# A change to a kernel

A Trainium2 kernel in raw Bass. Each change is traced through the code before it is run; then its result is given, and at the end why.

## The inputs

From the reference program:

~~~python
D_MODEL = 2048
BATCH = 1
SEQ = 256
DEPTH = 2
N_A_LAYERS = DEPTH // 2
N_B_LAYERS = DEPTH - N_A_LAYERS
RWKV_HEAD = 64
RWKV_HEADS = D_MODEL // RWKV_HEAD
D_DECAY_LORA = max(32, int(round(1.8 * D_MODEL ** 0.5 / 32)) * 32)
D_AAA_LORA = max(32, int(round(1.8 * D_MODEL ** 0.5 / 32)) * 32)
D_GATE_LORA = max(32, int(round(0.6 * D_MODEL ** 0.8 / 32)) * 32)
GN_EPS = 64e-5
MOBA_HEAD_DIM = 128
MOBA_HEADS = D_MODEL // MOBA_HEAD_DIM
MOBA_BLOCK = 256
MOBA_TOPK = 3
MOBA_Q_CHUNK = 32
NEG = -1e30
D_FF = ((8 * D_MODEL // 3 + 255) // 256) * 256
ALPHA = (2 * DEPTH) ** 0.25
BETA = (8 * DEPTH) ** -0.25
LN_EPS = 1e-5
kernel_name = "yoco_rwkv7_moba_deepnorm"
_drawn_inputs = setup_inputs
def setup_inputs(seed: int = 0) -> dict:
    key = jax.random.key(seed)
    ks = iter(jax.random.split(key, 40))
    f32 = jnp.float32
    D, F, H, N = D_MODEL, D_FF, RWKV_HEADS, RWKV_HEAD
    A, Bn = N_A_LAYERS, N_B_LAYERS
    HD = MOBA_HEADS * MOBA_HEAD_DIM
    def dense(shape, fan_in, scale=1.0):
        return jax.random.normal(next(ks), shape, f32) * (scale * fan_in ** -0.5)
    def noise(shape, s):
        return jax.random.normal(next(ks), shape, f32) * s
    ratio = jnp.arange(D, dtype=f32) / (D - 1)
    w0_base = -6.0 + 5.0 * ratio ** 0.85 + 0.5
    return {
        "x": jax.random.normal(next(ks), (BATCH, SEQ, D), f32),
        "a_mix": jax.random.uniform(next(ks), (A, 6, D), f32, 0.1, 0.9),
        "a_w_r": dense((A, D, D), D),
        "a_w_k": dense((A, D, D), D),
        "a_w_v": dense((A, D, D), D),
        "a_w_o": dense((A, D, D), D, BETA),
        "a_w0": w0_base[None, :] + noise((A, D), 0.1),
        "a_w1": dense((A, D, D_DECAY_LORA), D, 0.1),
        "a_w2": dense((A, D_DECAY_LORA, D), D_DECAY_LORA, 0.1),
        "a_a0": noise((A, D), 0.1),
        "a_a1": dense((A, D, D_AAA_LORA), D, 0.1),
        "a_a2": dense((A, D_AAA_LORA, D), D_AAA_LORA, 0.1),
        "a_g1": dense((A, D, D_GATE_LORA), D),
        "a_g2": dense((A, D_GATE_LORA, D), D_GATE_LORA),
        "a_k_k": 0.85 + noise((A, D), 0.02),
        "a_k_a": 1.0 + noise((A, D), 0.02),
        "a_r_k": -0.04 + noise((A, H, N), 0.02),
        "a_lnx_w": 1.0 + noise((A, D), 0.02),
        "a_lnx_b": noise((A, D), 0.02),
        "kv_w_k": dense((D, HD), D),
        "kv_w_v": dense((D, HD), D),
        "b_w_q": dense((Bn, D, HD), D),
        "b_w_o": dense((Bn, HD, D), HD, BETA),
        "ffn_w_gate": dense((DEPTH, D, F), D),
        "ffn_w_up": dense((DEPTH, D, F), D),
        "ffn_w_down": dense((DEPTH, F, D), F, BETA),
        "ln1_w": 1.0 + noise((DEPTH, D), 0.02),
        "ln1_b": noise((DEPTH, D), 0.02),
        "ln2_w": 1.0 + noise((DEPTH, D), 0.02),
        "ln2_b": noise((DEPTH, D), 0.02),
    }
def setup_inputs(seed=0):
    import zlib
    import numpy as np
    out = dict(_drawn_inputs(seed))
    spreads = {}
    factors = {'a_w1': 8.0,
     'a_w2': 8.0,
     'a_a0': 5.771,
     'a_a1': 8.0,
     'a_a2': 8.0,
     'a_k_k': 8.0,
     'a_k_a': 8.0,
     'a_r_k': 7.811,
     'a_lnx_w': 8.0,
     'a_lnx_b': 8.0}
    for name, (base, spread) in spreads.items():
        noise = np.random.default_rng([zlib.crc32(name.encode()), seed]).standard_normal(out[name].shape)
        drawn = base * np.exp(spread * noise) if base else spread * noise
        out[name] = __import__('jax').numpy.asarray(drawn.astype(out[name].dtype))
    for name, factor in factors.items():
        out[name] = (out[name] * factor).astype(out[name].dtype)
    return out
~~~

## The kernel

This version passes the check below. Parts that the changes do not touch are left out, as marked.

~~~python
from contextlib import ExitStack
import numpy as np
import concourse.bass as bass
from concourse import mybir
F32 = mybir.dt.float32
F32R = mybir.dt.float32r
ALU = mybir.AluOpType
ACT = mybir.ActivationFunctionType
AX = mybir.AxisListType
P = 128
D = 2048
T = 256
TT = T // P
KT = D // P
NB = 512
NJ = D // NB
FF = 5632
FT = FF // P
FB = FF // NB
KC = 2
RING = 4
PLAIN = 3
SOLID = 2
FK = 4
FU = FK * 2
CJ = KT // KC
CF = FT // KC
# ... lines 28 to 33 left out
EARLY = GROUPS // 2
# ... lines 35 to 88 left out
PH = {}
_c = _j = 0
for _name, _jobs, _per in (("proj", 10, CJ), ("wo", NJ, CJ), ("up0", 2 * FB, CJ), ("down0", NJ, CF), ("kvq", 12, CJ),
                           ("ao", NJ, CJ), ("up1", 2 * FB, CJ), ("down1", NJ, CF)):
    assert _c % RING == 0 and _j % 2 == 0
    PH[_name] = (_c, _j)
    _c += _jobs * _per - (WHOLE if _name == "wo" else 0)
    _j += _jobs
CHUNKS = _c
class Count:
# ... lines 99 to 105 left out
    def enter(self, i, per):
        self.start, self.per = self.n, per
        self.base = i * per + self.start
        self.n = 0
    def leave(self, trips):
        assert self.n == self.per, (self.n, self.per)
        self.base, self.n = 0, self.start + trips * self.per
def trunk(nc, x, rows, rwkv_rows, lora, w, consts, ln_rows, y):
    with ExitStack() as ctx:
        def sem(name):
            return ctx.enter_context(nc.semaphore(name))
        def sb(name, shape, dt=F32, stack=ctx):
            return stack.enter_context(nc.sbuf_tensor(name, shape, dt))
        stats = sb("stats", [P, TT, NJ, 6])
        mv = sb("mv", [P, TT, 2])
        var = sb("var", [P, TT])
        rstd = sb("rstd", [P, TT])
        small = sb("small", [P, 32])
        gsm = sb("gsm", [P, 5, 8])
        nsmall = sb("nsmall", [P, 48])
        idle = sb("idle", [P, 10])
        bsum = sb("bsum", [P, TT, 2 * PAIRS])
        asm = [sb(f"asm{n}", [P, 3, 2, 2]) for n in range(2)]
        pad_ring = sb("pad_ring", [P, 176])
        raw = sb("raw", [P, RING, KC, NB])
        with ExitStack() as early:
            rec2 = sb("rec2", [P, 8192], stack=early)
        whi = sb("whi", [P, RING, KC, NB], F32R)
        wlo = sb("wlo", [P, RING, KC, NB], F32R)
        with ExitStack() as early:
            a2t = sb("a2t", [P, 8192], stack=early)
        ahi = sb("ahi", [P, KT, T], F32R)
        alo = sb("alo", [P, KT, T], F32R)
        ident = sb("ident", [P, P])
        mixT = sb("mixT", [P, 6 * KT])
        lnT = sb("lnT", [P, 2 * 2 * 2 * KT])
        pad_big = sb("pad_big", [P, 32])
        with ExitStack() as early:
            big = sb("big", [P, 124 * 256], stack=early)
        common = sb("common", [P, 36 * 256])
        hThi = sb("hThi", [P, FT, T], F32R)
        hTlo = sb("hTlo", [P, FT, T], F32R)
        ps = ctx.enter_context(nc.psum_tensor("ps", [P, 8, NB], F32))
        def carve(base, at, *shape):
            n = int(np.prod(shape))
            v = base[:, at:at + n]
            if len(shape) == 1:
                return v
            names = "abcd"[:len(shape)]
            return v.rearrange(f"p ({' '.join(names)}) -> p {' '.join(names)}", **{q: n for q, n in zip(names[:-1], shape[:-1])})
        KB = 256
        K_ = carve(big, 0, TT, D)
        L_ = carve(big, 16 * KB, TT, D)
        hw = carve(big, 32 * KB, T)
        ha = carve(big, 33 * KB, T)
        hg = carve(big, 34 * KB, 2, T)
        mtmp = carve(big, 36 * KB, 2, KC, T)
        R_ = carve(big, 40 * KB, TT, D)
        KN_ = carve(big, 56 * KB, TT, D)
        A_ = carve(big, 72 * KB, TT, D)
        xT = carve(big, 88 * KB, KT, T + 1)
        V_ = carve(big, 88 * KB, TT, D)
        xxT = carve(big, 104 * KB + KB // 2, KT, T)
        LK = big[:, 16 * KB:96 * KB].rearrange("p (n x) -> p n x", n=2)
        rowsn = carve(big, 121 * KB, P)
        rowsl = carve(big, 122 * KB, P)
        xn = K_
        w1 = carve(big, 56 * KB, KT, LR)
        a1 = carve(big, 62 * KB, KT, LR)
        g1 = carve(big, 40 * KB, KT, LG)
        w2 = carve(big, 0, D)
        a2 = carve(big, 8 * KB, D)
        places = {"a2t": [a2t, 0, 28 * KB], "rec2": [rec2, 0, 8192]}
# ... lines 179 to 184 left out
        masks = carve(big, 121 * KB, C_CAP - C_TI)
# ... lines 186 to 195 left out
        MQ = tmp("a2t", 2, 3, P)
        S = tmp("a2t", 2, 3, CHUNK)
        PC = carve(pad_ring, 0, 3, 2, 4)
        y_sq = carve(big, 32 * KB, TT, 2 * P)
        parb, parw = carve(a2t, 28 * KB, 2, 2 * P), carve(a2t, 30 * KB, 2, 2 * P)
        g2p = [tmp("rec2", 2, 2 * P) for _ in range(3)]
        E = carve(big, 36 * KB, 2, TT, 2 * P)
        BH = (A_, K_)
# ... lines 204 to 209 stand in the diff
        hF = carve(a2t, KT * T, KT, T)
        gtmp = carve(common, 32 * KB, TT, NB)
        wb = carve(big, 40 * KB, 2, D)
        wb_last = carve(a2t, 0, 2, D)
        Kn = carve(big, 40 * KB, TT, D)
        Vn = carve(big, 56 * KB, TT, D)
        Qn = carve(big, 72 * KB, TT, D)
        okept = carve(big, 88 * KB, KEPT, 2, T)
        QKT = [carve(big, (100 + 4 * n) * KB, 2, 4 * P) for n in range(2)]
        Sm = [carve(big, (108 + 3 * n) * KB, 2, 3 * P) for n in range(2)]
        PT = [carve(big, (114 + 3 * n) * KB, 2, 3 * P) for n in range(2)]
        cap = carve(big, 120 * KB, 3 * P)
        raw_landed = [sem(f"raw_landed{s}") for s in range(RING)]
        hi_done, split_done, chunk_used = sem("hi_done"), sem("split_done"), sem("chunk_used")
        bank_free = [sem("bank_free0"), sem("bank_free1")]
# ... lines 225 to 233 left out
        masks_in, h0_in, wb_in, cap_in = (sem(n) for n in ("masks_in", "h0_in", "wb_in", "cap_in"))
# ... lines 235 to 258 left out
        y_out = sem("y_out")
        block = ctx.enter_context(nc.Block())
        @block.sync
        def _(sp):
            def chunk(c, s, src):
                if not isinstance(c, int) or c >= RING:
                    sp.wait_ge(split_done, c - (RING - 1))
                sp.dma_start(raw[:, s], src.rearrange("(k p) n -> p k n", p=P)).then_inc(raw_landed[s], 16)
            def stream(c0, mats, kt, col):
                for n, m in enumerate(mats):
                    for j in range(kt // KC):
                        c = n * (kt // KC) + j
                        chunk(c0 + c, c % RING, m[j * KC * P:(j + 1) * KC * P, col])
            def stream_first(c0, m):
                for ch in range(CJ):
                    if RING <= ch < RING + PLAIN:
                        sp.wait_ge(chunk_used, c0 + ch - RING + 1)
                    chunk(c0 + ch, ch % RING, m[ch * KC * P:(ch + 1) * KC * P, 0:NB])
            def blocks(c0, mats, kt, n, n0=0):
                per = len(mats) * kt // KC
                if per % RING:
                    with sp.Fori(0, n // 2) as i:
                        for b in range(2):
                            for j in range(kt // KC):
                                c = b * (kt // KC) + j
                                chunk(i * (2 * per) + (c0 + c), c % RING,
                                      mats[0][j * KC * P:(j + 1) * KC * P, bass.ds(i * (2 * NB) + (n0 + b) * NB, NB)])
                else:
                    with sp.Fori(0, n) as i:
                        stream(i * per + c0, mats, kt, bass.ds(i * NB + n0 * NB, NB))
            xv = x[0].rearrange("(t p) d -> p t d", p=P)
            for b in range(NJ):
                cs = slice(b * NB, (b + 1) * NB)
                sp.dma_start(xn[:, :, cs], xv[:, :, cs]).then_inc(x_in[b], 16)
            sp.wait_ge(wa1_in[1], 16)
            stream(0, [w["k"]], KT, slice(0, NB))
            for b in range(1, NJ):
                stream(b * CJ, [w["k"]], KT, slice(b * NB, (b + 1) * NB))
            blocks(PH["proj"][0] + NJ * CJ, [w["r"]], KT, NJ)
            blocks(PH["proj"][0] + 2 * NJ * CJ, [w["v"]], KT, SOLID)
            def load_g2(g):
                if g >= 3:
                    sp.wait_ge(gate_made, g - 2)
                sp.dma_start(g2p[g % 3], lora["g2"][:, g * 2 * P:(g + 1) * 2 * P].rearrange("(k p) n -> p k n", p=P)).then_inc(g2_in[g % 3], 16)
            for n in range(LATE * KT // FK):
                if n == RING:
                    sp.wait_ge(chunk_used, PH["wo"][0])
# ... lines 306 to 308 left out
                cs = slice((EARLY + n // (KT // FK)) * 2 * P, (EARLY + n // (KT // FK) + 1) * 2 * P)
                if n < RING:
                    sp.wait_ge(split_done, PH["wo"][0] - RING + n + 1)
                else:
                    sp.wait_ge(fill_used, n - RING + 1)
                sp.dma_start(rawf[:, s], w["v"][ch * FK * P:(ch + 1) * FK * P, cs].rearrange("(k p) n -> p k n", p=P)).then_inc(fill_landed[s], 16)
            for g in range(3, GROUPS):
                load_g2(g)
            for g in range(WHOLE):
                sp.wait_ge(fill_used, LATE * KT // FK - RING + g + 1)
                sp.dma_start(raw[:, g], w["o"][g * KC * P:(g + 1) * KC * P, 0:NB].rearrange("(k p) n -> p k n", p=P)).then_inc(fill_landed[g], 16)
            for e, (b, ch) in enumerate(ZOUT):
                if e < RING:
                    sp.wait_ge(w_used, e + 1)
                chunk(PH["wo"][0] + e, e % RING, w["o"][ch * KC * P:(ch + 1) * KC * P, b * NB:(b + 1) * NB])
            blocks(PH["wo"][0] + len(ZOUT), [w["o"]], KT, NJ - 2, 2)
            stream_first(PH["up0"][0], w["gate"][0])
            stream(PH["up0"][0] + CJ, [w["up"][0]], KT, slice(0, NB))
# ... lines 327 to 332 left out
            for e, (b, ch) in enumerate(OUT):
                chunk(PH["ao"][0] + e, e % RING, w["ao"][ch * KC * P:(ch + 1) * KC * P, b * NB:(b + 1) * NB])
            blocks(PH["ao"][0] + 2 * CJ, [w["ao"]], KT, NJ - 2, 2)
            stream_first(PH["up1"][0], w["gate"][1])
            stream(PH["up1"][0] + CJ, [w["up"][1]], KT, slice(0, NB))
            blocks(PH["up1"][0] + 2 * CJ, [w["gate"][1], w["up"][1]], KT, FB - 1, 1)
            blocks(PH["down1"][0], [w["down"][1]], FT, NJ)
            yv = y[0].rearrange("(t p) d -> p t d", p=P)
            for t in range(TT):
                for b in range(NJ):
                    cs = slice(b * NB, (b + 1) * NB)
                    sp.wait_ge(h_done, 3 * TT + t * NJ + b + 1)
                    sp.dma_start(yv[:, t, cs], H[:, t, cs]).then_inc(y_out, 16)
            sp.wait_ge(y_out, 16 * TT * NJ)
        @block.gpsimd
        def _(pool):
            xv = x[0].rearrange("(t p) d -> p t d", p=P)
            nc.gpsimd.memset(idle[:], 0.0).then_inc(idle_set, 1)
            pool.wait_ge(idle_set, 1)
            def wait_aside(k, ready, value):
                pool.wait_ge(ready, value)
                nc.gpsimd.tensor_tensor(idle[:, k:k + 1], idle[:, 0:1], idle[:, 0:1], ALU.mult)
            nc.gpsimd.dma_start(ident[:], consts[:, C_ID:C_ID + P]).then_inc(id_in, 16)
            nc.gpsimd.dma_start(rowsn[0:6 * KT], rows).then_inc(rows_in, 16)
# ... lines 357 to 370 left out
            for n in range(NJ):
                if n:
                    pool.wait_ge(nk_done, n)
                nc.gpsimd.dma_start(rk, rwkv_rows[2, n * NB:(n + 1) * NB].partition_broadcast(P)).then_inc(rk_in, 16)
# ... lines 375 to 388 left out
            def naturals(g):
                cs = slice(g * 2 * P, (g + 1) * 2 * P)
                Pi, Pn, Pe = E[:, 0], E[:, 1], L_[:, :, cs]
                pool.wait_ge(decay_done, g + 1)
                then(5, nc.gpsimd.tensor_tensor(Pe, Pe, Pi, ALU.mult))
                nc.gpsimd.tensor_tensor(KN_[:, :, cs], KN_[:, :, cs], Pe, ALU.mult)
                nc.gpsimd.tensor_tensor(R_[:, :, cs], R_[:, :, cs], Pi, ALU.mult)
                for m in BH:
                    last = nc.gpsimd.tensor_tensor(m[:, :, cs], m[:, :, cs], Pn, ALU.mult)
# ... lines 398 to 400 left out
            def bonus(g):
                cs = slice(g * 2 * P, (g + 1) * 2 * P)
                def heads(m):
                    return m[:, :, cs].rearrange("p t (h i) -> p t h i", i=HD)
# ... lines 405 to 408 left out
                nc.gpsimd.tensor_tensor(KN_[:, :, cs], KN_[:, :, cs], across(parb[:, g % 2]), ALU.add).then_inc(bonus_set, 1)
            def finish(g):
                yv, vv, gv = (m[:, :, g * 2 * P:(g + 1) * 2 * P] for m in (R_, KN_, L_))
# ... lines 412 to 414 left out
                then(4, nc.gpsimd.tensor_tensor(yv, yv, across(parw[:, g % 2]), ALU.mult))
                then(5, nc.gpsimd.tensor_tensor(yv, yv, vv, ALU.add))
                nc.gpsimd.tensor_tensor(yv, yv, gv, ALU.mult).then_inc(zz_done, 1)
            naturals(0)
            pool.wait_ge(chunk_used, PH["wo"][0])
# ... lines 420 to 441 left out
            nc.gpsimd.dma_start(H, xv).then_inc(h0_in, 16)
# ... lines 443 to 447 left out
            load_wb(1, chunk_used, PH["kvq"][0])
            nc.gpsimd.dma_start(cap, consts[:, C_CAP:C_END]).then_inc(cap_in, 16)
            load_wb(2, qk_tr, STEPS)
            pool.wait_ge(chunk_used, PH["down1"][0])
            nc.gpsimd.dma_start(wb_last, lnw(3)).then_inc(wb_in, 16)
# ... lines 453 to 455 left out
        def _(pe):
            mm, tr = nc.tensor.matmul, nc.tensor.transpose
            def chunk(c, ch, parity, kt, hi, lo):
                s = (ch + (CF * parity if kt == FT else 0)) % RING
                pe.wait_ge(split_done, c + (ch + 1))
                for k2 in range(KC):
                    k = ch * KC + k2
                    for t in range(TT):
                        o, tok = ps[:, 2 * parity + t, :], slice(t * P, (t + 1) * P)
                        mm(o, hi[:, k, tok], whi[:, s, k2, :], start=(k == 0), stop=False)
                        mm(o, hi[:, k, tok], wlo[:, s, k2, :], start=False, stop=False)
                        last = mm(o, lo[:, k, tok], whi[:, s, k2, :], start=False, stop=(k == kt - 1))
                last.then_inc(chunk_used, 1)
            def job(c, u, parity, kt, hi, lo):
                pe.wait_ge(bank_free[parity], u + 1)
                for ch in range(kt // KC):
# ... lines 472 to 491 stand in the diff
                        last.then_inc(tile_done, 1)
            def last_two(c, j, kt, hi, lo):
                job(c, j // 2, 0, kt, hi, lo)
                last_job(c + kt // KC, j // 2, kt, hi, lo)
            def first_job(c, u, ready, ready0):
                pe.wait_ge(bank_free[0], u + 1)
                for ch in range(CJ):
                    pe.wait_ge(ready, ready0 + ch + 1)
                    chunk(c, ch, 0, KT, ahi, alo)
            def jobs(c0, j0, n, kt, hi, lo):
                per = kt // KC
                with pe.Fori(0, n // 2) as i:
                    for b in range(2):
                        job(i * (2 * per) + (c0 + b * per), i + j0 // 2, b, kt, hi, lo)
# ... lines 506 to 509 left out
            for g in range(KT // KC):
                pe.wait_ge(x_in[g * KC * P // NB], 16)
                if g >= 4:
                    pe.wait_ge(xt_copied, g - 3)
                for k2 in range(KC):
                    for t in range(TT):
                        k = g * KC + k2
                        last = tr(ps[:, 4 + g % 4, k2 * T + t * P:k2 * T + (t + 1) * P], xn[:, t, k * P:(k + 1) * P], ident[:])
                last.then_inc(xt_made, 1)
            pe.wait_ge(xt_copied, KT // KC)
            for n, (m, buf) in enumerate(((w1, L_), (a1, A_))):
                pe.wait_ge(wa1_in[n], 16)
                mx = buf.rearrange("p t (k n) -> p (t k) n", n=T)
                for k in range(KT):
                    pe.wait_ge(lmix_done, n * KT + k + 1)
                    last = mm(ps[0:LR, 4 + n, 0:T], m[:, k, :], mx[:, k, :], start=(k == 0), stop=(k == KT - 1))
# ... lines 526 to 528 left out
            for k in range(KT):
                pe.wait_ge(lmix_done, 2 * KT + k + 1)
                for m in range(2):
                    last = mm(ps[:, 6 + m, 0:T], g1[:, k, m * P:(m + 1) * P], mx[:, k, :], start=(k == 0), stop=(k == KT - 1))
# ... lines 533 to 536 left out
            for n in range(2 * NJ):
# ... lines 538 to 540 left out
                for t in range(TT):
                    last = mm(ps[:, 4 + 2 * (n % 2) + t, :], h[0:LR + 1, t * P:(t + 1) * P],
                              m[0:LR + 1, (n % NJ) * NB:(n % NJ + 1) * NB], start=True, stop=True)
# ... lines 544 to 549 left out
            def decays(g):
                cs = slice(g * 2 * P, (g + 1) * 2 * P)
# ... lines 552 to 554 left out
                mm(ps[:, 4], tri_i, L_[:, :, cs], start=True, stop=True)
# ... lines 556 to 727 left out
            def out_parts(n):
                for _ in range(n):
                    g, k2, t = part[0] // 4, part[0] // 2 % 2, part[0] % 2
# ... lines 731 to 801 left out
            for b in range(2):
                pe.wait_ge(bank_free[b], 6)
# ... lines 804 to 836 left out
            def z_chunk(e):
                b, ch = ZOUT[e]
                if ch == 0:
                    pe.wait_ge(bank_free[b], j // 2 + 1)
                pe.wait_ge(z_tr_done, ZMADE[ch])
                pe.wait_ge(split_done, c + e + 1)
                for k2 in range(KC):
                    k = ch * KC + k2
                    for t in range(TT):
                        o, tok, s = ps[:, 2 * b + t, :], slice(t * P, (t + 1) * P), e % RING
# ... lines 847 to 849 left out
                last.then_inc(chunk_used, 1)
# ... lines 851 to 855 left out
            def normed_job(n, name):
# ... lines 857 to 865 left out
                def plain(t, ch):
                    tok = slice(t * P, (t + 1) * P)
                    pe.wait_ge(ln_aff, (n * TT + t) * NJ + ch // 2 + 1)
                    pe.wait_ge(raw_landed[ch], (c // RING + 1) * 16)
# ... lines 870 to 872 left out
                    if t:
                        last.then_inc(chunk_used, 1)
                for b in range(NJ):
                    turned(0, b)
                pe.wait_ge(bank_free[0], j // 2 + 1)
# ... lines 878 to 888 left out
            def ffn(layer):
                c0, j0 = PH[f"up{layer}"]
                u0 = layer * FB
                def h_transposes(i):
                    pe.wait_ge(bank_free[1], i + (j0 // 2 + 2 - u0))
# ... lines 894 to 905 left out
                pe.wait_ge(bank_free[0], j // 2 + 1)
# ... lines 907 to 919 left out
            def heads_tr(i):
                pe.wait_ge(bank_free[i // 2 % 2], (j + i // 2) // 2 + 2)
# ... lines 922 to 957 left out
            def out_chunk(e):
                b, ch = OUT[e]
                if ch == 0:
                    pe.wait_ge(bank_free[b], PH["ao"][1] // 2 + 1)
                pe.wait_ge(olo_set, ch + 1)
                pe.wait_ge(split_done, PH["ao"][0] + e + 1)
                for k2 in range(KC):
                    k = ch * KC + k2
                    for t in range(TT):
                        o, tok, s = ps[:, 2 * b + t, :], slice(t * P, (t + 1) * P), e % RING
# ... lines 968 to 970 left out
                last.then_inc(chunk_used, 1)
            def linear(p, n):
                b, ch = p // 2 + 1, p % 2 * 4 + n
                if ch == 0:
                    pe.wait_ge(bank_free[b % 2], (j + b) // 2 + 1)
# ... lines 976 to 1007 left out
        def _(act):
            A = nc.scalar.activation
            def split_hi(c, u, n):
                for ch in range(n):
                    s = (c + ch if isinstance(c, int) else ch) % RING
                    act.wait_ge(raw_landed[s], ((c + ch) // RING + 1 if isinstance(c, int) else u + ch // RING + 1) * 16)
                    if not isinstance(c, int) or c + ch >= RING:
                        act.wait_ge(chunk_used, c + (ch - RING + 1))
                    nc.scalar.copy(whi[:, s], raw[:, s]).then_inc(hi_done, 1)
            act.wait_ge(rows_made, 2)
            nc.scalar.copy(mixT[:], ps[:, 0, 0:6 * KT]).then_inc(bank_free[0], 1)
            nc.scalar.copy(lnT[:], ps[:, 2, 0:P]).then_inc(bank_free[1], 1)
            for g in range(KT // KC):
                act.wait_ge(xt_made, g + 1)
                nc.scalar.copy(xT[:, g * KC:(g + 1) * KC, 1:T + 1], ps[:, 4 + g % 4, :].rearrange("p (k t) -> p k t", k=KC)).then_inc(xt_copied, 1)
            split_hi(0, 0, RING)
            def operand_hi(n, g):
                act.wait_ge(mix_done, n * (KT // KC) + g + 1)
                nc.scalar.copy(ahi[:, g * KC:(g + 1) * KC], xxT[:, g * KC:(g + 1) * KC] if n == 2 else mtmp[:, g % 2]).then_inc(mixhi_done, 1)
# ... lines 1027 to 1029 left out
            nc.scalar.copy(ha[0:LR], ps[0:LR, 5, 0:T]).then_inc(lora1_copied, 1)
# ... lines 1031 to 1041 left out
            def project(c0, n, dst, col=0):
                with act.Fori(0, n // 2) as i:
                    for b in range(2):
                        split_hi(i * (2 * CJ) + (c0 + b * CJ + RING), i * (2 * CJ // RING) + (c0 + b * CJ + RING) // RING, CJ)
                        act.wait_ge(chunk_used, i * (2 * CJ) + (c0 + (b + 1) * CJ))
                        nc.scalar.copy(dst[:, :, bass.ds(i * (2 * NB) + (col + b * NB), NB)], ps[:, 2 * b:2 * b + 2, :]).then_inc(bank_free[b], 1)
            def decays(g):
# ... lines 1049 to 1056 left out
                cs = slice(g * 2 * P, (g + 1) * 2 * P)
                A(L_[:, :, cs], L_[:, :, cs], ACT.Exp, scale=DECAY).then_inc(decay_done, 1)
            def evacuate(c0, b, dst):
                act.wait_ge(chunk_used, c0 + (b + 1) * CJ)
                nc.scalar.copy(dst[:, :, b * NB:(b + 1) * NB], ps[:, 2 * (b % 2):2 * (b % 2) + 2, :]).then_inc(bank_free[b % 2], 1)
            def square(n):
                act.wait_ge(sq_asked, n + 1)
                A(ntmp, KN_[:, :, n * NB:(n + 1) * NB], ACT.Square).then_inc(sq_done, 1)
# ... lines 1065 to 1086 left out
            act.wait_ge(bank_free[0], 6)
            act.wait_ge(bank_free[1], 6)
            def turned(g, a):
# ... lines 1090 to 1095 left out
                nc.scalar.copy(BK[:, a], ps[:, 5 + 2 * a].rearrange("p (n t c) -> p n t c", n=2, t=TT)).then_inc(q["bkT_set"], 1)
# ... lines 1097 to 1099 left out
            def value_part(g, a):
# ... lines 1101 to 1104 left out
                (nc.scalar.copy(dst, src) if a else move(dst, src)).then_inc(q["av_set"], 1)
            def outer(g, l, aside=None):
                act.wait_ge(ixt_made, 5 * g + l)
                if l < 5:
                    nc.scalar.copy(XT[g % 2][:, 0], ps[:, 0, T:2 * T]).then_inc(xt_kept, 1)
# ... lines 1110 to 1113 left out
                else:
                    nc.scalar.copy(XT[g % 2][:, 0], ps[:, 0, T:2 * T])
                    nc.scalar.copy(XT[g % 2][:, 1], ps[:, 2, 0:T]).then_inc(ixt_set, 1)
            def keep(g):
                act.wait_ge(fill_used, (g - EARLY + 1) * (KT // FK))
                nc.scalar.copy(V_[:, :, g * 2 * P:(g + 1) * 2 * P], ps[:, 3, :].rearrange("p (t c) -> p t c", t=TT)).then_inc(fill_copied, 1)
# ... lines 1120 to 1125 left out
            def solutions(g, a):
# ... lines 1127 to 1129 left out
                (nc.scalar.copy(UHW[:, a], src) if a else move(UHW[:, a], src)).then_inc(q["uhw_set"], 1)
# ... lines 1131 to 1136 left out
            def keep_gate(g):
                act.wait_ge(gate_made, g + 1)
                nc.scalar.copy(L_[:, :, g * 2 * P:(g + 1) * 2 * P], ps[:, 3, :].rearrange("p (t c) -> p t c", t=TT)).then_inc(gate_kept, 1)
            def keep_zt(g, bank):
                act.wait_ge(z_tr, g + 1)
                nc.scalar.copy(zf[:, KC * g:KC * (g + 1)], ps[:, bank, :].rearrange("p (k t) -> p k t", k=KC)).then_inc(zt_kept, 1)
# ... lines 1143 to 1197 left out
            def z_hi(g, src):
# ... lines 1199 to 1201 left out
                nc.scalar.copy(ahi[:, k], src).then_inc(zhi_done, 1)
# ... lines 1203 to 1206 left out
            split_hi(c, 0, 1)
            split_hi(c + 1, 0, 1)
            squares(GROUPS - 1)
            z_hi(6, z_bank(6))
            split_hi(c + 2, 0, 1)
            for g in range(WHOLE):
                z_hi(g, zf[:, KC * g:KC * (g + 1)])
            split_hi(c + 3, 0, 10)
            z_hi(7, z_bank(5))
            split_hi(c + 13, 0, len(ZOUT) + (NJ - 2) * CJ - 13)
            def quiet_jobs(c0, n, kt):
                per = kt // KC
                with act.Fori(0, n // 2 - 1) as i:
                    split_hi(i * (2 * per) + (c0 + RING), i * (2 * per // RING) + (c0 + RING) // RING, 2 * per)
                c = c0 + (n - 2) * per + RING
                split_hi(c, c // RING, 2 * per - RING)
            def norm_affine(n, c0):
                def affine(t):
                    for b in range(NJ):
                        act.wait_ge(ln_tr, (n * TT + t) * NJ + b + 1)
                        for k2 in range(4):
                            k = 4 * b + k2
                            ins = A(hF[:, k, t * P:(t + 1) * P], ps[:, 4 + b, k2 * P:(k2 + 1) * P], ACT.Identity,
                                    scale=lnT[:, (n * 2) * KT + k:(n * 2) * KT + k + 1],
                                    bias=lnT[:, (n * 2 + 1) * KT + k:(n * 2 + 1) * KT + k + 1])
                            if t == 0 and k < PLAIN:
                                ins.then_inc(hi_done, 1)
                        ins.then_inc(ln_aff, 1)
                affine(0)
                act.wait_ge(raw_landed[PLAIN], (c0 // RING + 1) * 16)
# ... lines 1237 to 1242 stand in the diff
                def hidden_hi(i, f0):
                    act.wait_ge(h_tr, i + 1)
                    A(hThi[:, f0, :], ps[:, 4:6, :].rearrange("p a (k t) -> p (a k) t", k=2), ACT.Copy).then_inc(hhi_done, 1)
                split_hi(c0 + RING, c0 // RING + 1, CJ)
                act.wait_ge(chunk_used, c0 + CJ)
                A(gtmp, ps[:, 0:2, :], ACT.Silu).then_inc(bank_free[0], 1)
                split_hi(c0 + RING + CJ, c0 // RING + 1 + CJ // RING, CJ)
                act.wait_ge(h_done, (1 if layer == 0 else 3) * TT)
                with act.Fori(0, FB - 1) as i:
                    c = i * (2 * CJ) + (c0 + 2 * CJ)
                    u = i * (2 * CJ // RING) + (c0 + 2 * CJ) // RING
                    split_hi(c + RING, u + 1, CJ)
                    act.wait_ge(h_tr, i + (u0 + 1))
                    act.wait_ge(chunk_used, c + CJ)
                    A(gtmp, ps[:, 0:2, :], ACT.Silu).then_inc(bank_free[0], 1)
                    hidden_hi(i + u0, bass.ds(i * 4, 4))
                    split_hi(c + (RING + CJ), u + (1 + CJ // RING), CJ)
# ... lines 1260 to 1266 stand in the diff
            c = PH["kvq"][0]
            for b in range(2):
                split_hi(c + RING + b * CJ, (c + RING + b * CJ) // RING, CJ)
                if b == 0:
                    act.wait_ge(h_done, 2 * TT)
                act.wait_ge(chunk_used, c + (b + 1) * CJ)
                nc.scalar.copy(Kn[:, :, b * NB:(b + 1) * NB], ps[:, 2 * b:2 * b + 2, :]).then_inc(bank_free[b], 1)
            project(c + 2 * CJ, 2, Kn, 2 * NB)
            project(c + NJ * CJ, NJ, Vn)
            q0 = c + 2 * NJ * CJ
            def keep_q(b):
                act.wait_ge(chunk_used, q0 + (b + 1) * CJ)
                nc.scalar.copy(Qn[:, :, b * NB:(b + 1) * NB], ps[:, 2 * (b % 2):2 * (b % 2) + 2, :]).then_inc(bank_free[b % 2], 1)
# ... lines 1280 to 1286 left out
            def keep_pt(i):
                act.wait_ge(pt_made, i + 1)
                nc.scalar.copy(PT[i % 2], ps[:, 4:6, 0:3 * P]).then_inc(pt_set, 1)
            def keep_out(i):
                act.wait_ge(o_made, i + 1)
                if i < KEPT:
                    nc.scalar.copy(okept[:, i], ps[:, 6:8, 0:T]).then_inc(o_kept, 1)
                    return
                act.wait_ge(chunk_used, min(PH["ao"][0], PH["ao"][0] - CJ + i + 1))
                nc.scalar.copy(ahi[:, 2 * i:2 * i + 2], ps[:, 6:8, 0:T]).then_inc(ohi_set, 1)
            def hand_over(i):
                act.wait_ge(chunk_used, PH["ao"][0] - CJ + i + 1)
                nc.scalar.copy(ahi[:, 2 * i:2 * i + 2], okept[:, i]).then_inc(ohi_set, 1)
            A(nsmall[:, 0:1], rstd[:, 0:1], ACT.Exp)
            split_hi(q0 + RING, 0, CJ)
            keep_q(0)
            for p in range(STEPS):
# ... lines 1304 to 1306 left out
                split_hi(ahead, 0, 1)
                if p == 5:
                    hand_over(0)
                split_hi(ahead + 1, 0, 1)
# ... lines 1311 to 1314 left out
                split_hi(ahead + 2, 0, 1)
# ... lines 1316 to 1318 left out
                split_hi(ahead + 3, 0, 1)
                if p == 5:
                    hand_over(3)
                if p:
                    keep_out(p - 1)
            c = PH["ao"][0] + 8 + RING
            split_hi(c, 0, 2)
            keep_pt(STEPS - 1)
            split_hi(c + 2, 0, 1)
            keep_out(STEPS - 1)
# ... lines 1329 to 1334 stand in the diff
            step = Count(dve_step)
            def then(ins):
                step.up(ins)
                dve.wait_ge(dve_step, step.now())
            def rsqrt_seed(dst, src, t):
                I32 = mybir.dt.int32
                then(V.tensor_scalar(t.bitcast(I32), src.bitcast(I32), 1, None, ALU.logical_shift_right))
                then(V.tensor_scalar(dst.bitcast(I32), t.bitcast(I32), -1.0, float(0x5F3759DF), ALU.mult, ALU.add))
# ... lines 1343 to 1350 left out
            def split_lo(c, n, s0=0):
                for ch in range(n):
                    s = (s0 + ch) % RING
                    dve.wait_ge(hi_done, c + (ch + 1))
                    V.tensor_tensor(wlo[:, s], raw[:, s], whi[:, s].bitcast(F32), ALU.subtract).then_inc(split_done, 1)
# ... lines 1356 to 1358 left out
            for g in range(KT // KC):
                dve.wait_ge(xt_copied, g + 1)
                k = slice(g * KC, (g + 1) * KC)
                V.tensor_tensor(xxT[:, k], xT[:, k, 0:T], xT[:, k, 1:T + 1], ALU.subtract).then_inc(xx_done, 1)
            dve.wait_ge(xx_done, KT // KC)
            dve.wait_ge(bank_free[0], 1)
# ... lines 1365 to 1374 left out
            def mix(n, m, g):
                if n:
                    dve.wait_ge(chunk_used, n * NJ * CJ - CJ + g + 1)
                if n < 2 and (g >= 2 or n):
                    dve.wait_ge(act_ready, n * (KT // KC) + g - 1)
                for k2 in range(KC):
                    k = g * KC + k2
                    ins = mixed(xxT[:, k] if n == 2 else mtmp[:, g % 2, k2], m, k)
                ins.then_inc(mix_done, 1)
            def tail(n, g):
                dve.wait_ge(mixhi_done, n * (KT // KC) + g + 1)
                V.tensor_tensor(alo[:, g * KC:(g + 1) * KC], xxT[:, g * KC:(g + 1) * KC] if n == 2 else mtmp[:, g % 2],
                                ahi[:, g * KC:(g + 1) * KC].bitcast(F32), ALU.subtract).then_inc(act_ready, 1)
            def normalise(n, part):
                cs = slice(n * NB, (n + 1) * NB)
                kn, b_, k_ = (m[:, :, cs] for m in (KN_, A_, K_))
                k_k, k_a = (bcast_row(R_[:, j, cs]) for j in range(2))
# ... lines 1392 to 1397 left out
                if part == 0:
                    dve.wait_ge(bank_free[n % 2], 2 + n // 2)
# ... lines 1400 to 1416 left out
            def bonus(n):
                cs = slice(n * NB, (n + 1) * NB)
                dve.wait_ge(bank_free[n % 2], 4 + n // 2)
# ... lines 1420 to 1427 left out
            def quiet(c0, n, kt=KT):
                per = kt // KC
# ... lines 1430 to 1507 left out
            def group_norm(i, part):
                cs = slice(i * 2 * P, (i + 1) * 2 * P)
                yv = R_[:, :, cs]
# ... lines 1511 to 1519 left out
                elif part == 1:
                    V.tensor_tensor(heads(yv), heads(yv), per_head(gsm[:, 1]), ALU.subtract).then_inc(y_centred, 1)
# ... lines 1522 to 1531 left out
                else:
                    V.tensor_tensor(heads(yv), heads(yv), per_head(gsm[:, 3]), ALU.mult).then_inc(y_normed, 1)
            dve.wait_ge(chunk_used, PH["wo"][0])
# ... lines 1535 to 1584 left out
            def z_lo(g, src):
                k = slice(g * KC, (g + 1) * KC)
                dve.wait_ge(zhi_done, ZMADE[g])
                V.tensor_tensor(alo[:, k], src, ahi[:, k].bitcast(F32), ALU.subtract).then_inc(z_tr_done, 1)
            def z_bank(bank):
                return ps[:, bank, :].rearrange("p (k t) -> p k t", k=KC)
            def finish(g):
                yv, vv, gv = (m[:, :, g * 2 * P:(g + 1) * 2 * P] for m in (R_, KN_, L_))
                dve.wait_ge(parw_in[g % 2], 16 * (g // 2 + 1))
                dve.wait_ge(gate_kept, g + 1)
                then(V.tensor_tensor(yv, yv, bcast_row(parw[:, g % 2]), ALU.mult))
                then(V.tensor_tensor(yv, yv, vv, ALU.add))
                V.tensor_tensor(yv, yv, gv, ALU.mult).then_inc(last_z, 1)
# ... lines 1598 to 1616 left out
            def residual(c0, kt, n):
                per = kt // KC
                done = [c0 + (b + 1) * per for b in range(NJ)]
                if n in (0, 2):
                    order = (ZOUT, OUT)[n // 2]
                    done = [c0 + 1 + max(e for e, (b, _) in enumerate(order) if b == 0)] + [c0 + len(order) + m * per for m in range(3)]
                at = c0 + RING + {0: 9, 1: 1, 2: 2 * CJ - RING, 3: 1}[n]
                ends = [n + RING for n in done[:3]] + done[3:]
                if n in (0, 2):
                    ends[0] -= 1
# ... lines 1627 to 1634 stand in the diff
                    dve.wait_ge(chunk_used, done[b])
                    if b == 0 and n == 0:
                        dve.wait_ge(h0_in, 16)
                    cs = slice(b * NB, (b + 1) * NB)
                    V.scalar_tensor_tensor(out=Zn[:, :, cs], in0=H[:, :, cs], scalar=ALPHA, in1=ps[:, 2 * (b % 2):2 * (b % 2) + 2, :],
                                           op0=ALU.mult, op1=ALU.add).then_inc(bank_free[b % 2], 1)
                    dve.wait_ge(bank_free[b % 2], (c_jobs[n] + b) // 2 + 2)
                    for t in range(TT):
                        V.bn_stats(stats[:, t, b, :], Zn[:, t, cs])
            def last_block(c0, kt, n, t):
                c_next = c0 + NJ * kt // KC - (WHOLE if n == 0 else 0)
                cs = slice((NJ - 1) * NB, NJ * NB)
                if t == 0:
                    dve.wait_ge(tile_done, n + 1)
                else:
                    dve.wait_ge(chunk_used, c_next)
                ins = V.scalar_tensor_tensor(out=Zn[:, t, cs], in0=H[:, t, cs], scalar=ALPHA, in1=ps[:, 2 + t, :], op0=ALU.mult, op1=ALU.add)
                if t == 0 and c_next == CHUNKS:
                    then(ins)
                elif t == 0:
                    ins.then_inc(split_done, 1)
                    dve.wait_ge(split_done, c_next + 1)
                else:
                    ins.then_inc(bank_free[1], 1)
                    dve.wait_ge(bank_free[1], (c_jobs[n] + NJ - 1) // 2 + 2)
                then(V.bn_stats(stats[:, t, NJ - 1, :], Zn[:, t, cs]))
                then(V.bn_aggr(mv[:, t, :], stats[:, t]))
                I32 = mybir.dt.int32
                x, hx, y0, q = (m[:, t:t + 1] for m in (var, small[:, TT:2 * TT], rstd, small))
                ins = V.tensor_scalar(hx, mv[:, t, 1:2], LN_EPS, -0.5, ALU.add, ALU.mult)
                if c_next < CHUNKS:
                    ins.then_inc(split_done, 1)
# ... lines 1667 to 1672 left out
            def centred(t, b):
                cs = slice(b * NB, (b + 1) * NB)
                V.tensor_scalar(Zn[:, t, cs], Zn[:, t, cs], mv[:, t, 0:1], rstd[:, t:t + 1], ALU.subtract, ALU.mult).then_inc(xhat_done, 1)
            def split_act(n, g):
                dve.wait_ge(ln_aff, (n * TT + 1) * NJ + g // 2 + 1)
                k = slice(g * KC, (g + 1) * KC)
                then(V.tensor_copy(ahi[:, k], hF[:, k]))
                V.tensor_tensor(alo[:, k], hF[:, k], ahi[:, k].bitcast(F32), ALU.subtract).then_inc(ln_hi, 1)
            def norm(n, c_prev, kt, c0):
                for t in range(TT):
                    last_block(c_prev, kt, n, t)
# ... lines 1684 to 1690 left out
                dve.wait_ge(chunk_used, c0 + PLAIN)
                for g in range(PLAIN):
                    split_act(n, g)
            c_jobs = [PH["wo"][1], PH["down0"][1], PH["ao"][1], PH["down1"][1]]
            def natural(n, t, j):
                if j == 0:
                    dve.wait_ge(wb_in, (n + 1) * 16)
                    then(V.tensor_tensor(H[:, t], Zn[:, t], wb[:, 0], ALU.mult))
                else:
                    V.tensor_tensor(H[:, t], H[:, t], wb[:, 1], ALU.add).then_inc(h_done, 1)
# ... lines 1701 to 1709 left out
            def ffn(layer):
                c0, j0 = PH[f"up{layer}"]
                u0 = layer * FB
                def multiply(c_end, up_seen):
                    dve.wait_ge(bank_free[0], up_seen)
                    dve.wait_ge(chunk_used, c_end)
                    V.tensor_tensor(gtmp, gtmp, ps[:, 2:4, :], ALU.mult).then_inc(bank_free[1], 1)
                def hidden_lo(i, f0):
                    dve.wait_ge(hhi_done, i + 1)
                    V.tensor_tensor(hTlo[:, f0, :], ps[:, 4:6, :].rearrange("p a (k t) -> p (a k) t", k=2),
                                    hThi[:, f0, :].bitcast(F32), ALU.subtract).then_inc(hlo_done, 1)
# ... lines 1721 to 1762 left out
            def out_lo(i):
                dve.wait_ge(ohi_set, i + 1)
                V.tensor_tensor(alo[:, 2 * i:2 * i + 2], okept[:, i] if i < KEPT else ps[:, 6:8, 0:T],
                                ahi[:, 2 * i:2 * i + 2].bitcast(F32), ALU.subtract).then_inc(olo_set, 1)
# ... lines 1767 to 1794 left out
            residual(PH["down1"][0], FT, 3)
            dve.wait_ge(wb_in, 4 * 16)
            for t in range(TT):
                last_block(PH["down1"][0], FT, 3, t)
                for b in range(NJ):
                    cs = slice(b * NB, (b + 1) * NB)
                    V.scalar_tensor_tensor(out=Zn[:, t, cs], in0=Zn[:, t, cs], scalar=mv[:, t, 0:1], in1=wb_last[:, 0, cs],
                                           op0=ALU.subtract, op1=ALU.mult).then_inc(xhat_done, 1)
                for b in range(NJ):
                    cs = slice(b * NB, (b + 1) * NB)
                    dve.wait_ge(xhat_done, (3 * TT + t) * NJ + b + 1)
                    V.scalar_tensor_tensor(out=H[:, t, cs], in0=Zn[:, t, cs], scalar=rstd[:, t:t + 1], in1=wb_last[:, 1, cs],
                                           op0=ALU.mult, op1=ALU.add).then_inc(h_done, 1)
_OUT = ((1, T, D), "float32")
def kernel(**inputs):
    import concourse.bacc as bacc
    from concourse.bass_utils import run_bass_kernel_spmd as run
    nc = bacc.Bacc("TRN2", target_bir_lowering=False, num_devices=1)
    arrays = {}
    def give(name, a):
        a = np.ascontiguousarray(a)
        arrays[name] = a
        return nc.dram_tensor(name, a.shape, mybir.dt.from_np(a.dtype), kind="ExternalInput").ap()
# ... lines 1818 to 1820 left out
    rwkv_rows = give("rwkv_rows", np.stack([i["a_k_k"][0], i["a_k_a"][0], i["a_r_k"][0].reshape(D), i["a_lnx_w"][0], i["a_lnx_b"][0]]))
# ... lines 1822 to 1826 left out
    ln = give("ln_rows", np.stack([np.stack([np.stack([i[f"ln{n}_w"][l], i[f"ln{n}_b"][l]]) for n in (1, 2)]) for l in range(DEPTH)]))
# ... lines 1828 to 1831 left out
~~~

## The check

Each version is built for the chip and then run in the instruction-level simulator with its race detector on. The run must end, and the outputs must be finite and agree with the reference within bounds. A version can fail by a data race, a semaphore race, a deadlock, NaN or inf, wrong values, a read of memory that it has not written, or a refusal by the build. The simulator fills memory that was never written with NaN and refuses most reads of bytes that still belong to an earlier tile.

## Change 1, to the kernel above

~~~diff
--- before.py
+++ after.py
@@ -204,6 +204,7 @@
         rk = carve(big, 32 * KB, NB)
         ntmp = carve(big, 36 * KB, TT, NB)
         zf = carve(big, 104 * KB + KB // 2, WHOLE * KC, T)
+        held_hi, held_lo = (m.rearrange("p (s k m) t -> p s k (m t)", s=RING, k=KC) for m in (ahi, alo))
         rawf = raw[:].rearrange("p s k n -> p s (k n)").rearrange("p s (k n) -> p s k n", k=FK)
         H = carve(common, 0, TT, D)
         Zn = carve(common, 16 * KB, TT, D)
@@ -472,20 +473,22 @@
                     chunk(c, ch, parity, kt, hi, lo)
             def last_job(c, u, kt, hi, lo):
                 per = kt // KC
+                held = 2 * RING if c + per == CHUNKS else RING
                 pe.wait_ge(bank_free[1], u + 1)
-                for ch in range(per - RING):
+                for ch in range(per - held):
                     chunk(c, ch, 1, kt, hi, lo)
                 for t in range(TT):
                     tok = slice(t * P, (t + 1) * P)
-                    for ch in range(per - RING, per):
+                    for ch in range(per - held, per):
                         s = (ch + (CF if kt == FT else 0)) % RING
+                        wh, wl = (held_hi, held_lo) if ch < per - RING else (whi, wlo)
                         if t == 0:
                             pe.wait_ge(split_done, c + ch + 1)
                         for k2 in range(KC):
                             k = ch * KC + k2
-                            mm(ps[:, 2 + t, :], hi[:, k, tok], whi[:, s, k2, :], start=False, stop=False)
-                            mm(ps[:, 2 + t, :], hi[:, k, tok], wlo[:, s, k2, :], start=False, stop=False)
-                            last = mm(ps[:, 2 + t, :], lo[:, k, tok], whi[:, s, k2, :], start=False, stop=(k == kt - 1))
+                            mm(ps[:, 2 + t, :], hi[:, k, tok], wh[:, s, k2, :], start=False, stop=False)
+                            mm(ps[:, 2 + t, :], hi[:, k, tok], wl[:, s, k2, :], start=False, stop=False)
+                            last = mm(ps[:, 2 + t, :], lo[:, k, tok], wh[:, s, k2, :], start=False, stop=(k == kt - 1))
                         if t == 1:
                             last.then_inc(chunk_used, 1)
                     if t == 0:
@@ -1237,6 +1240,13 @@
                 act.wait_ge(chunk_used, c0 + PLAIN - RING + 1)
                 nc.scalar.copy(whi[:, PLAIN], raw[:, PLAIN]).then_inc(hi_done, 1)
                 affine(1)
+            def held_out():
+                for ch in range(CHUNKS - 2 * RING, CHUNKS):
+                    s, late = ch % RING, ch >= CHUNKS - RING
+                    act.wait_ge(raw_landed[s], (ch // RING + 1) * 16)
+                    if late:
+                        act.wait_ge(chunk_used, ch - 2 * RING + 1)
+                    nc.scalar.copy((whi if late else held_hi)[:, s], raw[:, s]).then_inc(hi_done, 1)
             def ffn(layer):
                 c0, _ = PH[f"up{layer}"]
                 u0 = layer * FB
@@ -1260,7 +1270,7 @@
                 c = PH[f"down{layer}"][0] + RING
                 split_hi(c, c // RING, 1)
                 hidden_hi(u0 + FB - 1, slice((FB - 1) * 4, FB * 4))
-                split_hi(c + 1, c // RING, NJ * CF - RING - 1)
+                split_hi(c + 1, c // RING, NJ * CF - RING - 1 - layer * 2 * RING)
             norm_affine(0, PH["up0"][0])
             ffn(0)
             norm_affine(1, PH["kvq"][0])
@@ -1329,6 +1339,7 @@
             split_hi(c + 3, 0, NJ * CJ - 8 - RING - 3)
             norm_affine(2, PH["up1"][0])
             ffn(1)
+            held_out()
         @block.vector
         def _(dve):
             V = nc.vector
@@ -1627,8 +1638,9 @@
                 for b in range(NJ):
                     for ch in range(at, ends[b]):
                         s = ch % RING
+                        wh, wl = (held_hi, held_lo) if CHUNKS - 2 * RING <= ch < CHUNKS - RING else (whi, wlo)
                         dve.wait_ge(hi_done, ch + 1)
-                        V.tensor_tensor(wlo[:, s], raw[:, s], whi[:, s].bitcast(F32), ALU.subtract).then_inc(split_done, 1)
+                        V.tensor_tensor(wl[:, s], raw[:, s], wh[:, s].bitcast(F32), ALU.subtract).then_inc(split_done, 1)
                     at = ends[b]
                     if b == NJ - 1:
                         break
~~~

### Trace

1. The hunks in order.
   - Views: `held_hi, held_lo` re-view `ahi` and `alo` as `[P, RING, KC, 512]`.
   - PE `last_job`: `held` becomes 8 when `c + per == CHUNKS`; chunks before `per - RING` take weights from `held_hi`/`held_lo`. Touches `ps` banks 2 and 3, `split_done`, `chunk_used`.
   - ScalarE `held_out`: 8 chunks, the first four into `held_hi`, the last four into `whi`. Touches `raw_landed`, `chunk_used`, `hi_done`.
   - ScalarE `ffn`: the last `split_hi` is shortened by `layer * 2 * RING`.
   - ScalarE: `held_out()` is called after `ffn(1)`.
   - VectorE `residual`: chunks in `[CHUNKS-8, CHUNKS-4)` use the held pair for the low half.

2. View shapes. `ahi` is `[P, 16, 256]`. With `s=4, k=2` the pattern `p (s k m) t -> p s k (m t)` gives m=2 and 2*256 = 512 = `NB`, contiguous. Slot s occupies 1024 elements, and 4 slots fill the 4096 exactly. The dtype is F32R, as for `whi`. The call is on the tensor itself, where `rawf` uses `raw[:]`. The language's own example writes `tensor.rearrange(...)`, so nothing printed shows a refusal.

3. Slot arithmetic. Let c0 be the start of down1, so CHUNKS = c0+88 and c0 % 4 = 0. The last job starts at c0+66. PE uses `s = (ch + CF) % RING` = (ch+22)%4. For ch=14 that is 0, and the absolute chunk c0+80 also has slot 0. For ch=21 it is 3, and c0+87 has slot 3. `held_out` and `residual` use `ch % RING` of the absolute number, so the slots agree. `ch < per - RING` means 14..17, that is c0+80..c0+83, the same range as VectorE's test. The mapping closes.

4. Counts. In `ffn(1)`, c = c0+4; `split_hi(c, ..., 1)` covers c0+4, and `split_hi(c + 1, ..., 88-4-1-8)` covers 75 chunks, c0+5..c0+79. `held_out` covers c0+80..c0+87. `hi_done` therefore still reaches CHUNKS in order. For layer 0 the subtraction is 0. VectorE's ends are c0+26, c0+48, c0+70, c0+88, so `split_done` also advances one per chunk. PE adds 14 `chunk_used` from `chunk` and 8 in the t=1 pass, 22 in all.

5. Can the enlarged tail hang? Late chunk c0+84 waits `chunk_used >= ch - 7` = c0+77, that is, chunk c0+76 used; this is ch=10 of the last job, an ordinary chunk. c0+87 waits for c0+80, that is, chunk c0+79 used (ch=13), also ordinary. None of these waits needs a held chunk to be used. The DMA of chunk c waits `split_done >= c - 3`, which VectorE provides after each split. No cycle appears.

6. Reuse of `whi`/`wlo`. Late chunk ch takes the slot last used by ch-8, since ch-4 sits in the held pair. `act.wait_ge(chunk_used, ch - 2 * RING + 1)` covers that reader. VectorE's write of `wlo` follows `hi_done`, so it inherits the order. `raw` slot order is unchanged. The skipped wait on early chunks is only for `ahi`, which needs its own check.

7. Who else uses the bytes of `ahi` and `alo` during down1? PE's last reads under those names are in up1. ScalarE has waited on down1 values of `chunk_used` before `held_out`, so those reads are over. The matmuls of down1 take the FT-deep operand; `hThi` and `hTlo` are separate allocations.

8. Aliases must be checked too. The allocation reads:
   `with ExitStack() as early: a2t = sb("a2t", [P, 8192], stack=early)`
   then `ahi = sb("ahi", [P, KT, T], F32R)` and `alo = ...`. `a2t` is released before `ahi` is allocated, so its 8192*4 = 32768 bytes are given to `ahi` (16384) and `alo` (16384). The code uses this overlay deliberately: `hF = carve(a2t, KT * T, KT, T)` starts at element 4096, the first byte of `alo`, and `split_act` computes `alo[:, k]` in place from `hF[:, k]`.

9. Does any `a2t` view live in down1? `wb_last = carve(a2t, 0, 2, D)` is 2*2048 = 4096 elements from element 0: exactly the bytes of `ahi`, hence of `held_hi`. GpSimd writes it:
   `pool.wait_ge(chunk_used, PH["down1"][0])`
   `nc.gpsimd.dma_start(wb_last, lnw(3)).then_inc(wb_in, 16)`.
   The DMA starts once up1 is used, when `ahi` was free before this change.

10. Readers of `wb_last`. VectorE waits `dve.wait_ge(wb_in, 4 * 16)` after `residual(..., 3)` and then reads `wb_last[:, 0, cs]` and `wb_last[:, 1, cs]` as final scale and bias. So `ahi`'s bytes are occupied from the start of down1 to the end of the kernel.

11. Is the DMA ordered with `held_out`'s writes? The new write is `nc.scalar.copy((whi if late else held_hi)[:, s], raw[:, s])` for c0+80..c0+83. Waits before it include `raw_landed[s]` (posted by the sync engine's DMAs) and earlier `chunk_used` chains. None follows completion of the `wb_last` DMA. Its completion appears only in `wb_in` reaching 64, and the printed wait on 64 is VectorE's, after `residual`, later than the splits of these chunks. The DMA's start is ordered after c0, but its end is ordered with no ScalarE instruction. The Trainium skill (DMA page) states that the completion semaphore is the ordering an author has; a DMA that landed earlier in time is no substitute. So two writes of the same bytes are unordered, and PE's matmul reads of `held_hi` are unordered with the DMA's write as well.

12. Slot by slot: slots 0 and 1 of `held_hi` cover elements 0..2047, the scale row; slots 2 and 3 cover the bias row. All four writes meet the DMA's destination. Even if the DMA lands first, which is likely with some 80 chunks between, the weights overwrite the scale and bias, and y would be wrong.

13. `held_lo` lies on `alo`, the bytes of `hF`. `hF` is last read by `split_act` in `norm(2, ...)`, before up1's matmuls, and `wb_last` ends at element 4095. VectorE's low-half writes close without conflict.

14. Ranking. The unordered DMA and ScalarE writes exist on every schedule, and a detector that looks at ordering meets them at the first held copy, before the output is compared. Wrong scale and bias would follow at the end. The forecast is a data race on the bytes shared by `wb_last` and `held_hi`.

Verdict before the run: it fails with a data race (chance of passing: 3 in 100).

### Result

The version failed with a data race.

~~~text
RaceCondition: Single-core race (core 0)
WRITE(ahi) without proper synchronization with prior op WRITE(a2t) that updates wb_in to 64, but this WRITE only waited on wb_in >= 48. The prior op is SDMA packets on SWDGE queue 0 (qPoolDynamic) engines 0,1,2,3,4,5,6,7,8,9,10,11,12,13,14,15 (#37 on engine 0).
Prior Instruction I-2066 :  PL DMACopy wait:S[chunk_used]>=676 out=[dt.float32@a2t_set:[[8192, 128], [1, 4096]]] in=[dt.float32@ln_rows_set+12288:[[0, 128], [1, 4096]]] queue=qPoolDynamic mode=Copy oob_is_err=True cce_op=AluOpType.bypass single_packet=False ant_dge_precooked=False  update:S[wb_in]+=16
Current Instruction I-14368 : ACT TensorCopy wait:S[raw_landed0]>=3040 out=[dt.float32r@ahi_set:[[4096, 128], [1, 1024]]] in=[dt.float32@raw_set:[[4096, 128], [1, 1024]]]  update:S[hi_done]++1
~~~

## Trying a fix

Steps 9 to 12 found it: I-2066 is the `wb_last` DMA into `a2t`, raising `wb_in` to 64; I-14368 is the first `held_hi` copy, ordered only after 48. A wait by ScalarE on `wb_in` alone would save no values, so `wb_last` gets other bytes, free by the tail: spent `hThi` tiles.

~~~diff
--- before.py
+++ after.py
@@ -212,5 +212,5 @@
         gtmp = carve(common, 32 * KB, TT, NB)
         wb = carve(big, 40 * KB, 2, D)
-        wb_last = carve(a2t, 0, 2, D)
+        wb_last = carve(big, 40 * KB, 2, D)
         Kn = carve(big, 40 * KB, TT, D)
         Vn = carve(big, 56 * KB, TT, D)
@@ -450,5 +450,5 @@
             nc.gpsimd.dma_start(cap, consts[:, C_CAP:C_END]).then_inc(cap_in, 16)
             load_wb(2, qk_tr, STEPS)
-            pool.wait_ge(chunk_used, PH["down1"][0])
+            pool.wait_ge(chunk_used, CHUNKS - 2 * RING)
             nc.gpsimd.dma_start(wb_last, lnw(3)).then_inc(wb_in, 16)
         def half(n):
~~~

`wb_last` now covers `hThi` tiles 4 to 19. At `chunk_used` 756 the last job has finished its chunk 13, and its tail reads only tiles 28 to 43. VectorE's splits through 763 need at most 756 used chunks, so the later DMA closes no cycle. The remaining risk is a second fault in the held slots; it looks small. Chance of passing: 88 in 100.

The patched version passed the check.

The pass confirms both edits together, though the patched version was not run on a chip. They cure the fault, and all eight chunks stay held. The scale and bias load gives up its early start at 676. Waiting for 756 is slightly late: tile 19 belongs to chunk 9 of the last job, so 752 would free the bytes. Holding only two extra chunks, with both halves in `alo`, may be another repair; it was not run.

## Why change 1 failed

The deciding rule is in the DMA page of the Trainium skill: only the full completion count shows that a DMA's data has landed before a later engine access. Before the change nothing printed wrote `ahi` in down1, so VectorE's late wait was enough. A chip would be harmed: even if the DMA lands first, weights replace the scale and bias that VectorE reads afterwards (not run).

The trace in hindsight. The forecast was right. Steps 8 to 11 decided it: the byte overlay, then the missing order with the DMA's completion. Step 14 expected the failure at the first held copy, and it came there.

Step 13 is false where it says `hF` "is last read by `split_act` in `norm(2, ...)`, before up1's matmuls": `split_act` follows `dve.wait_ge(chunk_used, c0 + PLAIN)`, so it comes after the first three chunks of that phase have been used. Its conclusion holds, since up1 precedes down1. The call of `norm` is left out.

The result settles step 2: the views built. Step 12's overwritten scale and bias was not run; the patched version does not have it, because `wb_last` no longer lies in `ahi`. Its pass also bears out the slots, counts and waits of steps 3 to 6, which it leaves unchanged.

To carry over. When a change borrows a buffer that looks idle, list every view carved from the released allocation beneath it, and check that every other access to those bytes, a DMA's by its completion, is ordered before the first borrowed write or after the last borrowed use, and that no value stored there before the borrowing is read after it.
